# A change to a kernel

A Trainium2 kernel in Tile. Each change is traced through the code before it is run; then its result is given, and at the end why.

## The inputs

From the reference program:

~~~python
D_MODEL = 1024
BATCH = 1
SEQ = 256
DEPTH = 2
MIX_WIDTH = D_MODEL
MLA_HEADS = 8
MLA_V = (MIX_WIDTH // 2) // MLA_HEADS
MLA_NOPE = 64
MLA_ROPE = 32
MLA_Q_LORA = D_MODEL // 4
MLA_KV_LORA = D_MODEL // 8
FOX_HEADS = 8
FOX_HEAD_DIM = (MIX_WIDTH // 2) // FOX_HEADS
FOX_W = FOX_HEADS * FOX_HEAD_DIM
IN_SPLITS = (MLA_Q_LORA, MLA_KV_LORA, MLA_ROPE, FOX_W, FOX_W, FOX_W, FOX_HEADS)
IN_COLS = sum(IN_SPLITS)
Q_BLOCK = 128
ROPE_THETA = 10000.0
D_FF = D_MODEL * 7 // 2
N_EXPERTS = 8
TOP_K = 2
EPS = 1e-6
kernel_name = "hybrid_mla_fox_adaln_moe_trunk"
_drawn_inputs = setup_inputs
def setup_inputs(seed: int = 0) -> dict:
    key = jax.random.key(seed)
    ks = jax.random.split(key, 24)
    L, LD, LM = DEPTH, (DEPTH + 1) // 2, DEPTH // 2
    D, F, E = D_MODEL, D_FF, N_EXPERTS
    def nrm(k, shape, scale):
        return jax.random.normal(k, shape, jnp.float32) * scale
    def gain(k, shape):
        return 1.0 + 0.05 * jax.random.normal(k, shape, jnp.float32)
    positions = (jnp.arange(SEQ, dtype=jnp.int32)[None, :]
                 + jax.random.randint(ks[2], (BATCH, 1), 0, 1024, dtype=jnp.int32))
    return {
        "x": nrm(ks[0], (BATCH, SEQ, D), 1.0),
        "c": nrm(ks[1], (BATCH, D), 1.0),
        "positions": positions,
        "ada_w": nrm(ks[3], (L, D, 6 * D), 0.5 * D ** -0.5),
        "ada_b": nrm(ks[4], (L, 6 * D), 0.02),
        "attn_norm_g": gain(ks[5], (L, D)),
        "w_in": nrm(ks[6], (L, D, IN_COLS), D ** -0.5),
        "q_norm_g": gain(ks[7], (L, MLA_Q_LORA)),
        "w_uq": nrm(ks[8], (L, MLA_Q_LORA, MLA_HEADS * (MLA_NOPE + MLA_ROPE)), MLA_Q_LORA ** -0.5),
        "kv_norm_g": gain(ks[9], (L, MLA_KV_LORA)),
        "w_ukv": nrm(ks[10], (L, MLA_KV_LORA, MLA_HEADS * (MLA_NOPE + MLA_V)), MLA_KV_LORA ** -0.5),
        "fox_forget_b": jax.random.uniform(ks[11], (L, FOX_HEADS), jnp.float32, 1.0, 4.0),
        "mla_out_g": gain(ks[12], (L, MLA_HEADS * MLA_V)),
        "fox_out_g": gain(ks[13], (L, FOX_W)),
        "w_o": nrm(ks[14], (L, MIX_WIDTH, D), MIX_WIDTH ** -0.5),
        "ffn_norm_g": gain(ks[15], (L, D)),
        "dense_w_gate": nrm(ks[16], (LD, D, F), D ** -0.5),
        "dense_w_up": nrm(ks[17], (LD, D, F), D ** -0.5),
        "dense_w_down": nrm(ks[18], (LD, F, D), F ** -0.5),
        "router_w": nrm(ks[19], (LM, D, E), D ** -0.5),
        "moe_w_gate": nrm(ks[20], (LM, E, D, F), D ** -0.5),
        "moe_w_up": nrm(ks[21], (LM, E, D, F), D ** -0.5),
        "moe_w_down": nrm(ks[22], (LM, E, F, D), F ** -0.5),
        "final_norm_g": gain(ks[23], (D,)),
    }
def setup_inputs(seed=0):
    import zlib
    import numpy as np
    out = dict(_drawn_inputs(seed))
    spreads = {}
    factors = {'q_norm_g': 5.492, 'mla_out_g': 2.803, 'fox_out_g': 3.305}
    for name, (base, spread) in spreads.items():
        noise = np.random.default_rng([zlib.crc32(name.encode()), seed]).standard_normal(out[name].shape)
        drawn = base * np.exp(spread * noise) if base else spread * noise
        out[name] = __import__('jax').numpy.asarray(drawn.astype(out[name].dtype))
    for name, factor in factors.items():
        out[name] = (out[name] * factor).astype(out[name].dtype)
    return out
~~~

## The kernel

This version passes the check below. Parts that the changes do not touch are left out, as marked.

~~~python
import math
from collections import deque
from contextlib import ExitStack
from functools import partial
from itertools import islice
import numpy as np
import concourse.bass as bass
import concourse.tile as tile
from concourse import mybir
from concourse.bass import ds
from concourse._compat import with_exitstack
F32 = mybir.dt.float32
F32R = mybir.dt.float32r
BF16 = mybir.dt.bfloat16
I32 = mybir.dt.int32
U32 = mybir.dt.uint32
AF = mybir.ActivationFunctionType
ALU = mybir.AluOpType
AX = mybir.AxisListType
P = 128
D = 1024
KD = D // P
S = 256
NB = S // P
H = 8
HD = 64
ROPE = 32
FF = 3584
NF = FF // P
E = 8
CH = 7
FC = FF // CH
NFC = FC // P
DEPTH = 2
EPS = 1e-6
MLA_SCALE = 96.0 ** -0.5
FOX_SCALE = 0.125
NEG = -1.0e30
CAP = P
V_ADAB, V_ATTN, V_FFN, V_QN, V_KVN, V_OUT, V_FB = 0, 48, 56, 64, 66, 67, 75
V_LAYER = 76
C_ID, C_FREQ, C_PHASE, C_SIGN, C_TRI, C_ONES, C_MASK, C_IOTA = 0, 128, 129, 130, 132, 260, 388, 644
C_ALL = 772
RAW = 2048
RAW_BUFS = 8
SPLIT = 1024
GATES = (2, 5)
FIRST = (0, 0)
HELD = ((1, 2), (1, 5))
SPLIT_BUFS = 4
MORE_BUFS = 2
LAST = 2
NATURAL = ((0, 1), (2, 3), (4, 5), (6, 7))
PAIRS = ((0, 2), (1, 3), (4, 6), (5, 7))
AHEAD = (1, 2)
TWO_PI = 2.0 * math.pi
ROUND = 12582912.0
PI_IN = 3.1415925
def _two_pi_parts():
    a = np.float32(6.28125)
    b = np.float32(np.floor((TWO_PI - float(a)) * 2.0 ** 21) / 2.0 ** 21)
    c = np.float32(TWO_PI - float(a) - float(b))
    return float(a), float(b), float(c)
class Stream:
    def __init__(self, nc, sources, pieces, raw_pool, split_pool, fold):
        self.nc, self.sources, self.pieces = nc, sources, pieces
        self.raw_pool, self.split_pool, self.fold = raw_pool, split_pool, fold
        self.left = [0] * len(sources)
        for u, *_ in pieces:
            self.left[u] += 1
        self.raw, self.pool_of, self.bufs = {}, {}, RAW_BUFS
        self.loaded = self.oldest = self.next_prep = 0
        self.prepped = self.given = self.released = 0
        self.ready, self.late, self.late_by = [], [], 6
        self.turns, self.low_turns = ([(split_pool, tag, SPLIT_BUFS)] * SPLIT_BUFS for tag in ("whi", "wlo"))
        self.halves, self.held = [], {}
    def extend(self, raws, high=(), low=()):
        for place in raws:
            self.pool_of[self.loaded] = place
            self.bufs += 1
            self.load()
        self.turns += [(*place, 1) for place in high]
        self.low_turns += [(*place, 1) for place in low]
    def load(self, most=None):
        while self.oldest < len(self.sources) and not self.left[self.oldest]:
            self.raw.pop(self.oldest)
            self.oldest += 1
        while self.loaded < min(self.oldest + (most or self.bufs), len(self.sources)):
            src, n = self.sources[self.loaded]
            pool, tag = self.pool_of.setdefault(self.loaded, self.pool_of.get(self.loaded - self.bufs,
                                                                               (self.raw_pool, "raw")))
            t = pool.tile([P, RAW], F32, tag=tag, name=f"raw{self.loaded}")
            self.nc.sync.dma_start(t[:, :n], src)
            self.raw[self.loaded] = t
            self.loaded += 1
    def prep(self, lazy=False):
        u, o, what = self.pieces[self.next_prep]
        self.load()
        raw = self.raw[u][:, o:o + SPLIT]
        i = self.next_prep
        self.next_prep += 1
        if what is not None:
            done = self.fold(raw, *what)
            if done is not None and what[:2] in HELD:
                self.held[what[:2]] = done
            elif done is not None:
                self.late.append([done, self.late_by])
            self.used(u)
        else:
            hi = self.place(self.turns, f"w{i}")
            self.nc.scalar.activation(hi, raw, AF.Copy)
            if not lazy:
                self.rest(len(self.ready))
            self.ready.append([hi])
            self.halves.append((u, raw, self.ready[-1]))
            self.prepped += 1
    def place(self, turns, name):
        turns.append(turns.pop(0))
        pool, tag, bufs = turns[-1]
        return pool.tile([P, SPLIT], F32R, tag=tag, name=name, bufs=bufs)
    def rest(self, n=None):
        n = len(self.ready) if n is None else n
        while (len(self.ready) - len(self.halves) < n and
               self.prepped - len(self.halves) < self.released + len(self.low_turns)):
            u, raw, parts = self.halves.pop(0)
            parts.append(self.place(self.low_turns, "lo"))
            self.nc.vector.tensor_sub(parts[1], raw, parts[0].bitcast(F32))
            self.used(u)
    def used(self, u):
        self.left[u] -= 1
        self.load()
    def pump(self, most=None, need=0, lazy=False):
        n = 0
        while self.next_prep < len(self.pieces) and (most is None or n < most):
            if self.pieces[self.next_prep][2] is None:
                ahead = len(self.turns) - (self.prepped >= self.given + need)
                if self.prepped >= self.released + ahead:
                    break
            self.prep(lazy)
            n += 1
    def idle(self, most):
        self.released = self.given
        self.pump(most)
        self.settle()
    def settle(self, every=False):
        left = []
        for item in self.late:
            if every or item[1] <= 0:
                for put in item[0]() or ():
                    put()
            else:
                item[1] -= 1
                left.append(item)
        self.late = left
    def get(self, n=1):
        self.settle()
        self.released = self.given
        self.pump(need=n)
        self.rest(n)
        self.given += n
        got, self.ready = self.ready[:n], self.ready[n:]
        assert [len(parts) for parts in got] == [2] * n
        return got if n > 1 else got[0]
@with_exitstack
def trunk_kernel(ctx: ExitStack, tc: tile.TileContext, x, c, positions, w_early, w_moe, router_w,
                 vecs, ada_b, final_g, consts, out):
    nc = tc.nc
    keep = ctx.enter_context(tc.tile_pool(name="keep", bufs=1))
    raw_pool = ctx.enter_context(tc.tile_pool(name="raws", bufs=RAW_BUFS))
    split_pool = ctx.enter_context(tc.tile_pool(name="splits", bufs=SPLIT_BUFS))
    tiny = ctx.enter_context(tc.tile_pool(name="tiny", bufs=2))
    row_pool = ctx.enter_context(tc.tile_pool(name="rowp", bufs=1))
    acc_pool = ctx.enter_context(tc.tile_pool(name="accs", bufs=1))
    qkv_pool = ctx.enter_context(tc.tile_pool(name="qkv", bufs=1, reuse_waits="tile"))
    gate_end = ctx.enter_context(ExitStack())
    gate_pool = gate_end.enter_context(tc.tile_pool(name="gate", bufs=1))
    psum = ctx.enter_context(tc.tile_pool(name="psum", bufs=1, space=bass.MemoryType.PSUM))
    ctx.enter_context(tc.manual_schedule())
    def scratch(shape, dtype, name):
        return tiny.tile(shape, dtype, tag="w2", name=name, bufs=4)
    def bank(tag, shape, name):
        return psum.tile(shape, F32, tag=tag, name=name, bufs={"A": 4, "B": 2, "C": 2}[tag])
    c_sb = keep.tile([P, KD], F32, name="c_sb")
    c_line = acc_pool.tile([1, D], F32, tag="acc", name="c_line")
    cn = keep.tile([P, C_ALL], F32, name="cn")
    vc = keep.tile([P, DEPTH * V_LAYER], F32, name="vc")
    x_sb = keep.tile([P, NB, D], F32, name="x_sb")
    rw = keep.tile([P, KD * E + P - E], F32, name="rw")
    pos_i = keep.tile([P, S], I32, name="pos_i")
    mod = [keep.tile([P, 48], F32, name=f"mod{l}") for l in range(DEPTH)]
    rope_t = keep.tile([P, S], F32, name="rope_t")
    eps = keep.tile([P, 1], F32, name="eps")
    one = keep.tile([P, 1], F32, name="one")
# ... lines 194 to 206 left out
    def vec(l, at, n):
        return vc[:, l * V_LAYER + at:l * V_LAYER + at + n]
    rows = {}
    def row(src, name, pool, at=0, n=D):
        t = pool.tile([P, n], F32, name=name)
        nc.gpsimd.dma_start(t, bass.AP(tensor=src.tensor, offset=src.offset + at, ap=[[0, P], [1, n]]))
        return t
    c_act = keep.tile([P, KD], F32, name="c_act")
# ... lines 215 to 218 left out
    def fold(w, l, section, k):
# ... lines 220 to 226 left out
        if section not in GATES:
            nc.vector.tensor_tensor_reduce(out=w, in0=w, in1=c_row, scale=1.0,
                                           scalar=vec(l, V_ADAB + section * KD + k, 1), op0=ALU.mult,
                                           op1=ALU.add, accum_out=mod[l][:, section * KD + k:section * KD + k + 1])
            return None
        if k == 0:
            tag = "c_row" if (l, section) == HELD[-1] else "acc"
            accs[l, section] = acc_pool.tile([P, D], F32, tag=tag, name="acc")
            nc.vector.tensor_scalar(accs[l, section], w, c_act[:, k:k + 1], None, ALU.mult)
        else:
            acc = accs[l, section]
            nc.vector.scalar_tensor_tensor(acc, w, c_act[:, k:k + 1], acc, ALU.mult, ALU.add)
        if k < KD - 1:
            return None
        def done():
            def add(hf, ps):
                g = rows[l, section][:, hf * 512:hf * 512 + 512]
                nc.vector.tensor_add(g, g, ps)
            for hf in range(2):
                ps = bank(fold_bank[0], [P, 512], "ps_fold")
                nc.tensor.matmul(ps, ones, accs[l, section][:, hf * 512:hf * 512 + 512], start=True, stop=True)
                yield partial(add, hf, ps)
        return done
    sources, pieces = [], []
    def unit(src, parts):
        n = SPLIT * len(parts)
        sources.append((bass.AP(tensor=src[0].tensor, offset=src[0].offset + src[1], ap=[[n, P], [1, n]]), n))
        for i, y in enumerate(parts):
            place[y] = (len(sources) - 1, i * SPLIT)
        return P * n
    place = {}
    order = early_order()
    at = 0
    for parts in early_units():
        at += unit((w_early, at), parts)
    at = {}
# ... lines 263 to 272 left out
    for y in order:
        pieces.append((*place[y], y[1:] if y[0] == "ada" else None))
    ws = Stream(nc, sources, pieces, raw_pool, split_pool, fold)
    halves = (slice(0, 512), slice(512, 1024))
    def mm3(out_, lh, ll, rh, rl, start, stop):
        nc.tensor.matmul(out_, lh, rh, start=start, stop=False)
        nc.tensor.matmul(out_, lh, rl, start=False, stop=False)
        nc.tensor.matmul(out_, ll, rh, start=False, stop=stop)
    def square_sum(src, dst):
        j = scratch([P, 512], BF16, "junk")
        nc.scalar.activation(j, src, AF.Square, accum_out=dst)
    def row_r(ss, n, name, between=None):
        r = tiny.tile([P, 1], F32, name="r_" + name, bufs=4)
        part = eps
        for i in range(ss.shape[1] - 1):
            m = tiny.tile([P, 1], F32, name="rs_m", bufs=4)
            nc.vector.scalar_tensor_tensor(m, ss[:, i:i + 1], 1.0 / n, part, ALU.mult, ALU.add)
            part = m
        if between:
            between()
        nc.scalar.activation(r, ss[:, -1:], AF.Ln, scale=1.0 / n, bias=part)
        nc.scalar.activation(r, r, AF.Exp, scale=-0.5)
        return r
    def diag(r):
        dg = tiny.tile([P, P], F32, name="diag", bufs=4)
        nc.vector.tensor_scalar(dg, ident, r, None, ALU.mult)
        return dg
    def turned(src, b, dg, ps, pairs=NATURAL):
        for pair in pairs[:len(ps)]:
            for k in pair:
                nc.tensor.matmul(ps[k // 2][:, k % 2, b * P:(b + 1) * P], src[:, b, k * P:(k + 1) * P], dg,
                                 start=True, stop=True)
    def turned_x():
        ps = [bank(tag, [P, 2, S], "ps_nt") for tag in "CCBB"]
        for b in range(NB):
            ss = tiny.tile([P, 2], F32, name="ss", bufs=4)
            for hf in range(2):
                square_sum(x_sb[:, b, hf * 512:hf * 512 + 512], ss[:, hf:hf + 1])
            turned(x_sb, b, diag(row_r(ss, D, "x")), ps)
        return ps
    def scale_of(l, at_g, section, pool, name):
        a = pool.tile([P, KD], F32, name=name)
        nc.vector.scalar_tensor_tensor(a, mod[l][:, section * 8:section * 8 + 8], 1.0,
                                       vec(l, at_g, KD), ALU.add, ALU.mult)
        return a
    def split(hi, lo, src):
        nc.scalar.activation(hi, src, AF.Copy)
        nc.vector.tensor_sub(lo, src, hi.bitcast(F32))
# ... lines 321 to 335 left out
    def first_modulated_T(ps, hi, lo, steps):
        a = tiny.tile([P, KD], F32, name="a_col")
# ... lines 338 to 352 left out
    def close(l, section, acc, parts, n, table=None, spare=None, pairs=PAIRS, early=0):
        ps = [bank(tag, [P, 2, S], "ps_nt") for tag in ("BCBC" if pairs is PAIRS else "BBCC")]
        rs, dg = [], []
        for b in range(NB):
            ss = tiny.tile([P, 2], F32, name="ss", bufs=4)
            for j in range(0 if b else early):
                for c in halves:
                    parts(j, b, c)
            for i, c in enumerate(halves):
                for j in range(0 if b else early, n):
                    parts(j, b, c)
                t = scratch([P, 512], F32, "gated")
                nc.vector.tensor_mul(t, acc[b][i], rows[l, section][:, c])
                nc.vector.tensor_add(x_sb[:, b, c], x_sb[:, b, c], t)
                square_sum(x_sb[:, b, c], ss[:, i:i + 1])
                if b and not i:
                    dg.append(diag(rs[0]))
            rs.append(row_r(ss, D, "x", ws.rest if b else None))
        dg.append(diag(rs[1]))
        if table:
            nc.scalar.preload_act_table_set(table)
        sums = ws.held.pop(spare)() if spare else iter(())
        bank_was, fold_bank[0] = fold_bank[0], "A"
        for b in range(NB):
            turned(x_sb, b, dg[b], ps, pairs)
            for put in islice(sums, 1):
                ws.late.append([partial(tuple, (put,)), 2])
        fold_bank[0] = bank_was
        return ps, rs
# ... lines 382 to 396 left out
    def column_products(hT_hi, hT_lo, ps):
        hi, lo = (x.rearrange("p (k m) -> p k m", k=KD) for x in ws.get())
        for k in range(KD):
            mm3(ps, hi[:, k], lo[:, k], hT_hi[:, k], hT_lo[:, k], k == 0, k == KD - 1)
# ... lines 401 to 417 left out
    def mixer(l, pool, ps_x, loads=None, steps=None):
        hT_hi = pool.tile([P, KD, S], F32R, tag="hi8", name="hT_hi")
        hT_lo = pool.tile([P, KD, S], F32R, tag="lo8", name="hT_lo")
# ... lines 421 to 424 left out
        def project(ps):
            column_products(hT_hi, hT_lo, ps)
            after()
        aside = []
        def after():
            ws.idle(2)
            for steps in aside:
                next(steps, None)
        ps_q = bank("A", [P, 2, S], "ps_q")
        ps_k = bank("A", [P, S], "ps_k")
        ps_g = bank("C", [P, S], "ps_g")
        low = [ps_q[:, 0], ps_k, ps_q[:, 1]]
        sq = pool.tile([P, 3, S], F32, tag="sq", name="sq", bufs=1)
        fq = qkv_pool.tile([P, H, S], F32, tag="q", name="fq")
        fk = qkv_pool.tile([P, H, S], F32, tag="k", name="fk")
        nc.gpsimd.memset(fq[64:96], 1.0)
        nc.gpsimd.memset(fk[64:96], 0.0)
        rot = pool.tile([P, S], F32, name="rot")
        cq_hi = pool.tile([P, 3, S], F32R, name="cq_hi")
        cq_lo = pool.tile([P, 3, S], F32R, name="cq_lo")
        def forget():
            def head_rows(name):
                return pool.tile([P, 3 * P], F32, tag="pr", name=name, bufs=3)[0:8, 0:S]
# ... lines 448 to 466 left out
        def norm_low_rank():
# ... lines 468 to 473 left out
            r = pool.tile([P, 2, S], F32, name="r_lr")
# ... lines 475 to 478 left out
            cf = pool.tile([P, 3, S], F32, tag="sq", name="cf", bufs=1)
            for m in range(3):
                nc.vector.scalar_tensor_tensor(cf[:, m], low[m],
                                               vec(l, V_QN + m, 1), r[:, m // 2], ALU.mult, ALU.mult)
            yield
            split(cq_hi, cq_lo, cf)
        first_products(hT_hi, hT_lo, (ps_g, low[0]), *(((range(KD - 1), (KD - 1,)), True) if steps else ()))
        after()
        aside.append(forget())
        for m in range(3):
            if m:
                project(low[m])
            else:
                after()
            nc.scalar.activation(sq[:, m], low[m], AF.Square)
        aside.append(norm_low_rank())
        for dst in (fq, fk):
# ... lines 496 to 502 left out
        sums = pool.tile([P, 2, NB, H], F32, name="sums")
        heads = [(1, h) for h in range(H)] + [(0, h) for h in range(H)]
        prob, probT, o_ps = {}, {}, {}
        def score(g, h):
# ... lines 507 to 510 left out
            sm = pool.tile([P, 3 * P], F32, name="sm", bufs=2)
            mx = tiny.tile([P, NB], F32, name="mx", bufs=3)
            pr = pool.tile([P, 3 * P], F32, tag="pr", name="pr", bufs=3)
# ... lines 514 to 520 left out
        v = qkv_pool.tile([P, 2, NB, 512], F32, tag="v", name="v")
# ... lines 522 to 537 left out
        def latent():
            nonlocal q, k
            ws.rest()
            q = qkv_pool.tile([P, H, S], F32, tag="q", name="q")
            k = qkv_pool.tile([P, H, S], F32, tag="k", name="k")
# ... lines 543 to 576 left out
        onT_hi = pool.tile([P, KD, S], F32R, tag="hi8", name="onT_hi")
        onT_lo = pool.tile([P, KD, S], F32R, tag="lo8", name="onT_lo")
        def turn(g, h):
            pr = prob.pop((g, h))
            ps = bank("B", [P, 3 * P], "ps_t")
            for i in range(3):
                nc.tensor.transpose(ps[:, i * P:(i + 1) * P], pr[:, i * P:(i + 1) * P], ident)
            pt = pool.tile([P, 3 * P], F32, name="pt", bufs=2)
            nc.scalar.activation(pt, ps, AF.Copy)
            probT[g, h] = pt
        def weigh(g, h):
            if h == 0:
                o_ps[g] = [bank("C", [P, 512], "ps_o") for _ in range(NB)]
            pt = probT.pop((g, h))
            d = slice(h * HD, min(h + 2, H) * HD)
            nc.tensor.matmul(o_ps[g][0][:, d], pt[:, 0:P], v[:, g, 0, d], start=True, stop=True)
            nc.tensor.matmul(o_ps[g][1][:, d], pt[:, P:2 * P], v[:, g, 0, d], start=True, stop=False)
            nc.tensor.matmul(o_ps[g][1][:, d], pt[:, 2 * P:], v[:, g, 1, d], start=False, stop=True)
        o_sb, o_dg = {}, {}
        def group_sums(g):
            rec = pool.tile([P, NB, H], F32, name="rec", bufs=2)
            nc.vector.reciprocal(rec, sums[:, g])
            o_sb[g] = pool.tile([P, NB, 512], F32, name="o_sb")
# ... lines 600 to 604 left out
            for b in range(NB):
                ss = tiny.tile([P, 1], F32, name="ss_o", bufs=4)
                square_sum(o_sb[g][:, b], ss)
                o_dg[g].append(diag(row_r(ss, 512, "o")))
        def group_T(g, between=None):
            ps = [bank("A" if g else "B", [P, 2, S], "ps_nt") for _ in range(2)]
            for b in range(NB):
                turned(o_sb[g], b, o_dg[g][b], ps)
            def high(kk, j):
                i = 4 * g + 2 * kk + j
                nc.scalar.activation(onT_hi[:, i], ps[kk][:, j], AF.Copy, scale=vec(l, V_OUT + i, 1))
            def low(kk, j):
                i = 4 * g + 2 * kk + j
                nc.vector.scalar_tensor_tensor(onT_lo[:, i], ps[kk][:, j], vec(l, V_OUT + i, 1),
                                               onT_hi[:, i].bitcast(F32), ALU.mult, ALU.subtract)
            for kk in range(2):
                for j in range(2):
                    high(kk, j)
                for j in range(2):
                    low(kk, j)
                    if between and not kk + j:
                        between()
        acc = []
        def out_part(kd, w, b, c, start, stop):
            hi, lo = w
            t = slice(b * P, (b + 1) * P)
            mm3(acc[b][c.start // 512], onT_hi[:, kd, t], onT_lo[:, kd, t], hi[:, c], lo[:, c], start, stop)
        def out_first(kd):
            if not acc:
                acc.extend([bank("A", [P, 512], "ps_w") for _ in range(2)] for _ in range(NB))
            w = ws.get()
            for b in range(NB):
                for hf in range(2):
                    out_part(kd, w, b, halves[hf], kd == 4, False)
        n = len(heads)
        for i in range(len(AHEAD), n + 3):
# ... lines 641 to 648 left out
            if i >= 3:
# ... lines 650 to 652 left out
                if l and i == n + 2:
                    ws.extend([(qkv_pool, "v")])
            if l and i == n - 1:
                ws.extend([(qkv_pool, "q"), (qkv_pool, "k")])
            if i == 13:
                group_T(1)
# ... lines 659 to 668 left out
        ws.pump(2, need=2)
        return close(l, 2, acc, lambda i, b, c: out_part(4 - LAST + i, last[i], b, c, False, i == LAST - 1), LAST,
                     "silu_and_others" if l == 0 else None, pairs=NATURAL if l else PAIRS)
    def dense(l, pool, ps_x):
        hT_hi = pool.tile([P, KD, S], F32R, name="dT_hi")
        hT_lo = pool.tile([P, KD, S], F32R, name="dT_lo")
        modulated_T(l, V_FFN, 4, 3, ps_x, hT_hi, hT_lo)
        acc = [[bank("A", [P, 512], "ps_d") for _ in range(2)] for _ in range(NB)]
        fold_bank[0] = "C"
        gs = {}
        def down(j, w, b, c):
            t = slice(b * P, (b + 1) * P)
            mm3(acc[b][c.start // 512], gs[j][0][:, t], gs[j][1][:, t], w[0][:, c], w[1][:, c], j == 0, j == NF - 1)
        for j in range(NF):
            if j:
# ... lines 684 to 700 left out
            s = pool.tile([P, S], F32, name="silu", bufs=2)
            nc.scalar.activation(s, ps[0], AF.Silu)
            nc.vector.tensor_mul(s, s, ps[1])
            g_hi = pool.tile([P, S], F32R, name="dg_hi", bufs=LAST + 1)
            g_lo = pool.tile([P, S], F32R, name="dg_lo", bufs=LAST + 1)
# ... lines 706 to 709 left out
        ws.pump(1, need=2)
        nc.scalar.preload_act_table_set("natural_log_exp_and_others")
        fold_bank[0] = "B"
        return close(l, 5, acc, lambda i, b, c: down(NF - LAST + i, last[i], b, c), LAST, spare=(1, 2), early=LAST - 1)
    def experts(l, outer, ps_x, rs):
        a = scale_of(l, V_FFN, 4, outer, "a_moe")
        xn = [outer.tile([P, NB, D], BF16, name=f"xn{i}") for i in range(3)]
        ident16 = outer.tile([P, P], BF16, name="ident16")
        tri16 = outer.tile([P, P], BF16, name="tri16")
        ones16 = outer.tile([P, P], BF16, name="ones16")
        for dst, src in ((ident16, ident), (tri16, tri), (ones16, ones)):
            nc.gpsimd.tensor_copy(dst, src)
        posm = outer.tile([P, NB, E], F32, name="posm")
        gates = outer.tile([P, NB, E], F32, name="gates")
        most = outer.tile([P, 1], I32, name="most")
        def shift_col(k):
            return mod[l][:, 24 + k:25 + k]
        back, xe = {}, {}
        def pick(e):
            pk = outer.tile([P, NB, CAP], BF16, name="pick")
            for b in range(NB):
                nc.vector.tensor_scalar(pk[:, b], iota, posm[:, b, e:e + 1], None, ALU.is_equal)
            xe[e] = []
            yield pk
            ps = bank("B", [P, S], "ps_b")
            for b in range(NB):
                nc.tensor.matmul(ps[:, b * P:(b + 1) * P], pk[:, b], ident16, start=True, stop=True)
            bt = outer.tile([P, S], F32R if e + 1 < E else F32, tag="back", name="back", bufs=2)
            nc.scalar.activation(bt, ps, AF.Copy)
            back[e] = bt
            yield pk
        with tc.tile_pool(name="route", bufs=1, reuse_waits="tile") as pool:
            hT = pool.tile([P, KD, S], F32, name="rT")
            rest = [pool.tile([P, D], F32, name="rest", bufs=2) for _ in range(NB)]
            nc.scalar.activation(xn[0][:, 0], x_sb[:, 0], AF.Copy, scale=rs[0])
            for k in range(KD):
                if k % 4 < 2:
                    nc.vector.tensor_scalar(hT[:, k], ps_x[k // 2][:, k % 2], a[:, k:k + 1],
                                            shift_col(k), ALU.mult, ALU.add)
                else:
                    nc.scalar.activation(hT[:, k], ps_x[k // 2][:, k % 2], AF.Identity,
                                         scale=a[:, k:k + 1], bias=shift_col(k))
            nc.scalar.activation(xn[0][:, 1], x_sb[:, 1], AF.Copy, scale=rs[1])
            for b in range(NB):
                nc.vector.scalar_tensor_tensor(rest[b], x_sb[:, b], rs[b], xn[0][:, b], ALU.mult,
                                               ALU.subtract)
                nc.scalar.activation(xn[1][:, b], rest[b], AF.Copy)
            ps = bank("A", [P, NB, P], "ps_r")
            for b in range(NB):
                for k in range(KD):
                    nc.tensor.matmul(ps[:, b], hT[:, k, b * P:(b + 1) * P], rw[:, k * E:k * E + P],
                                     start=(k == 0), stop=(k == KD - 1))
            fold_bank[0] = "C"
            puts = list(ws.held.pop((l, 5))())
            lg = pool.tile([P, NB, E], F32, name="lg")
            top = pool.tile([P, NB, E], F32, name="top")
            ix = pool.tile([P, NB, E], U32, name="ix")
            ixf = pool.tile([P, NB, 2], F32, name="ixf")
            w = outer.tile([P, 4, NB], F32, name="w")
            oh = outer.tile([P, 2, NB, E], F32, name="oh")
            sel = pool.tile([P, NB, E], BF16, name="sel")
            nc.vector.tensor_copy(lg, ps[:, :, 0:E])
            for b in range(NB):
                nc.vector.max_with_indices(top[:, b], ix[:, b], lg[:, b])
            nc.vector.tensor_copy(ixf, ix[:, :, 0:2])
            nc.vector.tensor_sub(w[:, 0], top[:, :, 1], top[:, :, 0])
            nc.scalar.activation(w[:, 1], w[:, 0], AF.Exp)
            nc.scalar.preload_act_table_set("silu_and_others")
            ws.released = ws.given
            ws.pump(1, lazy=True)
            for j in range(2):
                nc.vector.tensor_tensor(oh[:, j], iota[:, None, 0:E].to_broadcast([P, NB, E]),
                                        ixf[:, :, j:j + 1].to_broadcast([P, NB, E]), ALU.is_equal)
            nc.vector.tensor_add(sel, oh[:, 0], oh[:, 1])
            ps_p = bank("A", [P, 3, E], "ps_p")
            nc.tensor.matmul(ps_p[:, 0], tri16, sel[:, 0], start=True, stop=True)
            nc.tensor.matmul(ps_p[:, 1], ones16, sel[:, 0], start=True, stop=False)
            nc.tensor.matmul(ps_p[:, 1], tri16, sel[:, 1], start=False, stop=True)
            nc.tensor.matmul(ps_p[:, 2], ones16, sel[:, 0], start=True, stop=False)
            nc.tensor.matmul(ps_p[:, 2], ones16, sel[:, 1], start=False, stop=True)
            nc.vector.tensor_reduce(most, ps_p[:, 2], axis=AX.X, op=ALU.max)
            nc.vector.scalar_tensor_tensor(posm, ps_p[:, 0:2], 1.0, sel, ALU.add, ALU.mult)
            nc.vector.tensor_scalar(posm, posm, -1.0, None, ALU.add)
            picked = pick(0)
            pk = next(picked)
            def gating():
                nc.vector.tensor_scalar(w[:, 2], w[:, 1], 1.0, None, ALU.add)
                nc.vector.reciprocal(w[:, 2], w[:, 2])
                nc.vector.tensor_mul(w[:, 3], w[:, 1], w[:, 2])
                of = outer.tile([P, 2, NB, E], F32, name="of")
                for j in range(2):
                    nc.vector.tensor_tensor(of[:, j], oh[:, j],
                                            w[:, 2 + j, :, None].to_broadcast([P, NB, E]), ALU.mult)
                nc.vector.tensor_add(gates, of[:, 0], of[:, 1])
            overflow(l, hT, posm, gating, gates, most, [put.args[-1] for put in puts])
            ws.pump(2, lazy=True)
            for c in range(0, D, 256):
                if c == 512:
                    ws.rest(2)
                for b in range(NB):
                    nc.vector.tensor_sub(xn[2][:, b, c:c + 256], rest[b][:, c:c + 256], xn[1][:, b, c:c + 256])
        with tc.tile_pool(name="moe", bufs=1, reuse_waits="tile") as pool:
            def gather(e, pk):
                for k0 in range(0, KD, 2):
                    hi = pool.tile([P, 2, CAP], F32R, name=f"xe_hi{k0}")
                    lo = pool.tile([P, 2, CAP], F32R, name=f"xe_lo{k0}")
                    ps = bank("B", [P, 2, CAP], "ps_g")
                    for j in range(2):
                        n = 0
                        for part in xn:
                            for b in range(NB):
                                nc.tensor.matmul(ps[:, j], part[:, b, (k0 + j) * P:(k0 + j + 1) * P],
                                                 pk[:, b], start=(n == 0), stop=(n == 5))
                                n += 1
                    hf = scratch([P, 2, CAP], F32, "hf")
                    for j in range(2):
                        k = k0 + j
                        nc.scalar.activation(hf[:, j], ps[:, j], AF.Identity, scale=a[:, k:k + 1],
                                             bias=shift_col(k))
                    split(hi, lo, hf)
                    xe[e] += [(hi[:, j], lo[:, j]) for j in range(2)]
                    yield
            def wide(e, ps):
                for k in range(KD):
                    xe_hi, xe_lo = xe[e][k]
                    c = halves[k % 2]
                    if k % 2 == 0:
                        hi, lo = ws.get()
                    for lh, w in ((xe_hi, hi), (xe_hi, lo), (xe_lo, hi)):
                        nc.tensor.matmul(ps, lh, w[:, c], start=(k == 0 and lh is xe_hi and w is hi),
                                         stop=(k == KD - 1 and lh is xe_lo))
                    yield k
            y_ps, jobs = {}, deque()
            def step():
                job = jobs.popleft() if jobs else None
                if job is not None:
                    job()
            def turn(pend):
                e, ch, act = pend
                g = []
                yield e, ch, g
                if (e, ch) == (E - 1, CH - 1):
                    groups = [(f, f + 2, [pool.tile([P, 2, CAP], F32R, name=f"xe_{w}{f}")
                                          for w in ("hi", "lo")]) for f in range(0, NFC, 2)]
                else:
                    groups = [(0, NFC, [pool.tile([P, NFC, CAP], F32R, name=f"g_{w}") for w in ("hi", "lo")])]
                for f0, f1, (hi, lo) in groups:
                    n = f1 - f0
                    ps = bank("B", [P, n, P], "ps_gt")
                    for i in range(n):
                        nc.tensor.transpose(ps[:, i], act[:, (f0 + i) * P:(f0 + i + 1) * P], ident)
                    split(hi[:, :n], lo[:, :n], ps)
                    g += [(hi[:, i], lo[:, i]) for i in range(n)]
                    yield
            def down(pend):
                e, ch, g = pend
                if ch == 0:
                    y_ps[e] = [bank("C", [P, 512], "ps_y") for _ in range(2)]
                for f in range(NFC):
                    hi, lo = ws.get()
                    g_hi, g_lo = g[f]
                    last = ch == CH - 1 and f == NFC - 1
                    steps = [(hf, lh, w) for lh, w in ((g_hi, hi), (g_hi, lo), (g_lo, hi)) for hf in range(2)]
                    if last:
                        steps.sort(key=lambda s: s[0])
                    for hf, lh, w in steps:
                        nc.tensor.matmul(y_ps[e][hf], lh, w[:, hf * 512:(hf + 1) * 512],
                                         start=(ch == 0 and f == 0 and lh is g_hi and w is hi),
                                         stop=(last and lh is g_lo))
                    yield f
                    step()
            def finish(e):
                bt = back.pop(e)
                y = {}
                def gated(hf):
                    y[hf] = [scratch([P, 512], F32, "yt")]
                    nc.vector.tensor_mul(y[hf][0], y_ps[e][hf], rows[l, 5][:, hf * 512:hf * 512 + 512])
                def high(hf):
                    y[hf].append(scratch([P, 512], F32R, "y_hi"))
                    nc.scalar.activation(y[hf][1], y[hf][0], AF.Copy)
                def low(hf):
                    y[hf].append(scratch([P, 512], F32R, "y_lo"))
                    nc.vector.tensor_sub(y[hf][2], y[hf][0], y[hf][1].bitcast(F32))
                def scatter(b, hf):
                    ps = bank("B", [P, 512], "ps_sc")
                    t = slice(b * P, (b + 1) * P)
                    nc.tensor.matmul(ps, bt[:, t], y[hf][1], start=True, stop=False)
                    nc.tensor.matmul(ps, bt[:, t], y[hf][2], start=False, stop=True)
                    xs = x_sb[:, b, hf * 512:hf * 512 + 512]
                    nc.vector.scalar_tensor_tensor(xs, ps, gates[:, b, e:e + 1], xs, ALU.mult, ALU.add)
                steps = [[partial(f, hf) for f in (gated, high, low)] +
                         [partial(scatter, b, hf) for b in range(NB)] for hf in range(2)]
                (g0, h0, l0, *s0), (g1, h1, l1, *s1) = steps
                return [job for part in ((g0, h0), (l0, g1), s0[:1], s0[1:], (h1,), (l1,), s1[:1], s1[1:])
                        for job in (*part, None)]
            def last_rows(e, fg):
# ... lines 906 to 911 left out
                for b in range(NB):
                    ss = tiny.tile([P, 2], F32, name="ss", bufs=4)
# ... lines 914 to 931 left out
            for e in range(E):
                for ch in range(CH):
# ... lines 934 to 941 left out
                    act = pool.tile([P, FC], F32, name="act")
# ... lines 943 to 956 left out
                    def product():
                        if parts:
                            c = parts.popleft()
                            nc.vector.tensor_mul(act[:, c], act[:, c], pu[:, c])
# ... lines 961 to 973 left out
                    if ch == 0 and e:
                        jobs.extend(finish(e - 1))
                    if ch == CH - 2 and e + 1 < E:
                        pk = next(picked)
# ... lines 978 to 982 left out
            fg = raw_pool.tile([P, RAW], F32, tag="raw", name="fg")[:, :D]
# ... lines 984 to 987 left out
    def overflow(l, hT, posm, gating, gates, most, late):
        n = nc.values_load(most[0:1, 0:1], min_val=0, max_val=S)
        with tc.If(n > CAP):
            gating()
            more = scratch([P, NB, E], F32, "more")
            nc.vector.scalar_tensor_tensor(more, posm, float(CAP), gates, ALU.is_ge, ALU.mult)
            wall = w_moe.rearrange("(e n) -> e n", e=E)
            def rows_of(e, o, n_):
                return wall[ds(e, 1), o:o + P * n_].rearrange("a (p n) -> p (a n)", p=P)
            with tc.For_i(0, E, 1) as e:
                acc = [[bank("A", [P, 512], "ps_oa") for _ in range(2)] for _ in range(NB)]
                for ch in range(CH):
                    src, o = {}, ch * MOE_CHUNK
                    for parts in moe_units(0, ch):
                        n_ = SPLIT * len(parts)
                        for i, y in enumerate(parts):
                            src[y[0], y[3]] = rows_of(e, o, n_)[:, i * SPLIT:(i + 1) * SPLIT]
                        o += P * n_
                    for f in range(NFC):
                        c = slice(f * P, (f + 1) * P)
                        ps = bank("B", [P, 2, S], "ps_og")
                        for i, g in enumerate("gu"):
                            w = acc_pool.tile([P, KD, P], F32, tag=("c_row", "acc")[i], name=f"o{g}")
                            for k in range(KD):
                                nc.sync.dma_start(w[:, k], src[g, k // 2][:, halves[k % 2]][:, c])
                            for k in range(KD):
                                nc.tensor.matmul(ps[:, i], w[:, k], hT[:, k], start=(k == 0),
                                                 stop=(k == KD - 1))
                        s = scratch([P, S], F32, "osilu")
                        nc.scalar.activation(s, ps[:, 0], AF.Silu)
                        nc.vector.tensor_mul(s, s, ps[:, 1])
                        w = acc_pool.tile([P, D], F32, tag="c_row", name="od")
                        nc.sync.dma_start(w, src["d", f])
                        for hf in range(2):
                            for b in range(NB):
                                nc.tensor.matmul(acc[b][hf], s[:, b * P:(b + 1) * P],
                                                 w[:, hf * 512:(hf + 1) * 512],
                                                 start=(ch == 0 and f == 0),
                                                 stop=(ch == CH - 1 and f == NFC - 1))
                for b in range(NB):
                    for hf in range(2):
                        t = scratch([P, 512], F32, "ogated")
                        nc.vector.tensor_add(t, late[hf], rows[l, 5][:, hf * 512:hf * 512 + 512])
                        nc.vector.tensor_mul(t, acc[b][hf], t)
                        xs = x_sb[:, b, hf * 512:hf * 512 + 512]
                        nc.vector.scalar_tensor_tensor(xs, t, more[:, b, ds(e, 1)], xs, ALU.mult,
                                                       ALU.add)
    def gate_row(l, section):
        pool = gate_pool if section == 2 else row_pool
        rows[l, section] = pool.tile([P, D], F32, tag=f"gate{section}", name=f"gate{section}_{l}")
        nc.sync.dma_start(rows[l, section],
                          bass.AP(tensor=ada_b.tensor, offset=ada_b.offset + l * 6 * D + section * D,
                                  ap=[[0, P], [1, D]]))
    nc.sync.dma_start(vc, vecs)
    ws.load(1)
    nc.sync.dma_start(x_sb, x.rearrange("(b p) d -> p b d", p=P))
    ws.load()
    c_row = acc_pool.tile([P, D], F32, name="c_row")
    c_wide = row_pool.tile([P, KD, P], F32, tag="gate5", name="c_wide")
    every = tiny.tile([1, P], F32, tag="diag", name="every", bufs=4)
    nc.gpsimd.memset(every, 1.0)
    nc.gpsimd.memset(c_wide, 0.0)
    nc.vector.tensor_copy(c_wide[:, :, 0:1], c_act.rearrange("p (k o) -> p k o", o=1))
    for hf in range(2):
        ps = bank("A", [P, 512], "ps_c")
        c = slice(hf * 512, hf * 512 + 512)
        nc.tensor.matmul(ps, every, c_line[:, c], start=True, stop=True)
        nc.scalar.activation(c_row[:, c], ps, AF.Copy)
    rope_table()
    nc.scalar.preload_act_table_set("natural_log_exp_and_others")
    ws.pump(2)
    ps_x = turned_x()
    def bring(n, rest):
        ws.pump(n)
        ws.rest()
        if rest:
            rest()
    def bring_last(rest):
        nc.sync.dma_start(cn[:, C_TRI:], consts[:, C_TRI:])
        rest()
        ws.pump(3)
    steps = [(2, partial(bring, n)) for n in (2, 4, 5)] + [(1, partial(bring, 2)), (1, bring_last)]
    def more_loads():
        nc.sync.dma_start(rw[:, :KD * E], router_w.rearrange("p k e -> p (k e)"))
        gate_row(0, 2)
        gate_row(0, 5)
    with tc.tile_pool(name="mix0", bufs=1, reuse_waits="tile") as pool:
        ps_x, _ = mixer(0, pool, ps_x, more_loads, steps)
    gate_row(1, 2)
    with tc.tile_pool(name="ffn0", bufs=1, reuse_waits="tile") as pool:
        ps_x, _ = dense(0, pool, ps_x)
    gate_row(1, 5)
    with tc.tile_pool(name="mix1", bufs=1, reuse_waits="tile") as pool:
        ps_x, rs = mixer(1, pool, ps_x)
    gate_end.close()
    more_raws = ctx.enter_context(tc.tile_pool(name="raws2", bufs=MORE_BUFS, reuse_waits="tile"))
    ws.extend([(more_raws, "raw")] * MORE_BUFS, [(acc_pool, "c_row")], [(acc_pool, "acc")])
    with tc.tile_pool(name="ffn1", bufs=1, reuse_waits="tile") as outer:
        experts(1, outer, ps_x, rs)
def woven(pieces, folds):
    out, n = [], 0
    for i, x in enumerate(pieces):
        out.append(x)
        upto = (i + 1) * len(folds) // len(pieces)
        out += folds[n:upto]
        n = upto
    return out
def ada(l, *sections):
    return [("ada", l, s, k) for s in sections for k in range(KD)]
def early_order():
    order = [("ada", 0, s, k) for k in range(KD) for s in (1, 0)]
    order[14:] = [("ada", 0, 0, KD - 1), ("in", 0, 0, 0), ("ada", 0, 1, KD - 1)]
    order.insert(10, ("in", 0, 0, 3))
    for l in range(DEPTH):
        into = [("in", l, u, m) for u, m in [(0, 3)] + [(u, m) for u in range(4) for m in range(3 + (u > 0))]]
        into = [y for y in into if y not in order]
        low = [("uq", l, 0), ("uq", l, 1), ("ukv", l)]
        wo = [("wo", l, k) for k in (4, 5, 6, 7, 0, 1, 2, 3)]
        if l == 0:
            order += into[:2] + woven(into[2:], ada(0, 4) + ada(0, 3)[:2]) + low + ada(0, 2) + wo[:4] + ada(0, 3)[2:] + wo[4:]
            ffn = []
            for j in range(NF):
                ffn += [("dg", j), ("du", j)]
                if 0 < j < NF - LAST + 1:
                    ffn.append(("dd", j - 1))
            order += woven(ffn, ada(0, 5) + ada(1, 2, 4, 1, 0, 3))
            order += [("dd", NF - LAST + i) for i in range(LAST)]
        else:
            order += into[:4] + woven(into[4:], ada(1, 5)) + low + wo
    return order
def early_units():
    units, half = [], {}
    alone = (("ukv", 0), ("ukv", 1), ("in", 0, 0, 3), ("in", 0, 0, 0), ("ada", 0, 0, KD - 1), ("ada", 0, 1, KD - 1))
    for x in early_order():
        kind = x[0] == "ada"
        if x in alone:
            units.append([x])
        elif kind in half:
            half.pop(kind).append(x)
        else:
            units.append([x])
            half[kind] = units[-1]
    return units
def moe_units(e, ch):
    g, u = ([(w, e, ch, k) for k in range(KD // 2)] for w in "gu")
    d = [("d", e, ch, f) for f in range(NFC)]
    return [w[i:i + 2] for w in (g, u, d) for i in range(0, len(w), 2)]
def moe_order():
    order, prev = [], []
    for e in range(E):
        for ch in range(CH):
            order += [(w, e, ch, k) for w in "gu" for k in range(KD // 2)] + prev
            prev = [("d", e, ch, f) for f in range(NFC)]
    return order + prev
MOE_CHUNK = P * (2 * KD * FC + NFC * D)
def lay_out(inputs):
    f = {k: np.asarray(v) for k, v in inputs.items()}
    def stationary(w):
        k, n = w.shape
        return w.reshape(k // P, P, n // P, P).transpose(2, 1, 0, 3)
    def moving(w):
        k, n = w.shape
        return w.reshape(k // P, P, n)
    part = {}
    for l in range(DEPTH):
        a = f["ada_w"][l].reshape(P, KD, 6, D)
        for _, _, s, k in ada(l, *range(6)):
            part["ada", l, s, k] = (a[:, k, s] if s in GATES else
                                    a[:, :, s, k * P:(k + 1) * P] if (l, s) == FIRST else
                                    a[:, :, s, k * P:(k + 1) * P].transpose(2, 0, 1).reshape(P, D))
        w = f["w_in"][l]
        kr = w[:, 384:416]
        misc = np.concatenate([w[:, 1952:1960], np.zeros((D, 56), w.dtype), kr, kr[:, 16:], kr[:, :16]], 1)
        for u, x in enumerate((np.concatenate([w[:, :384], misc], 1), w[:, 416:928], w[:, 928:1440])):
            for m, y in enumerate(stationary(x)):
# ... lines 1163 to 1185 left out
    def joined(units):
        return np.concatenate([np.concatenate([part[x].reshape(P, -1) for x in u], 1).reshape(-1)
                               for u in units])
    w_early = joined(early_units())
    w_moe = joined([u for e in range(E) for ch in range(CH) for u in moe_units(e, ch)])
    def col(a):
        return a.reshape(-1, P).T
# ... lines 1193 to 1209 left out
    cn[64:, C_FREQ] = np.tile(freq, 4)
# ... lines 1211 to 1219 left out
def kernel(**inputs):
# ... lines 1221 to 1225 left out
    for name, a in lay_out(inputs).items():
        a = np.ascontiguousarray(a)
        arrays[f"in_{name}_dram"] = a
        args.append(nc.dram_tensor(f"in_{name}_dram", a.shape, mybir.dt.from_np(a.dtype),
                                   kind="ExternalInput").ap())
    args.append(nc.dram_tensor("out_0_dram", (S, D), F32, kind="ExternalOutput").ap())
# ... lines 1232 to 1236 left out
~~~

## The check

Each version is built for the chip and then run in the instruction-level simulator with its race detector on. The run must end, and the outputs must be finite and agree with the reference within bounds. A version can fail by a data race, a semaphore race, a deadlock, NaN or inf, wrong values, a read of memory that it has not written, or a refusal by the build. The simulator fills memory that was never written with NaN and refuses most reads of bytes that still belong to an earlier tile. Tile gives a tile its slot at its first write; tiles of one tag take their slots in the order in which the code first writes them, while other ready work may be reordered; a deadlock over slots is found when the kernel is built. The race detector takes semaphore waits and drains, with what follows from them, as order. Queue order serves between TensorE's matmuls and transposes, except in the row-tile case below; on another engine it does not order a compute instruction's write after an earlier compute instruction's read, whatever the distance. It also counts as data races, when nothing orders them, two engines on one PSUM bank and 32-partition quadrant, reads included; two matmuls from different row tiles of one tiling mode into one bank and quadrant; and two Pool instructions in which different Q7 cores both read or both write the same 16 partitions, the cores being counted from each operand's start partition. A wait on an engine's compute instruction covers its earlier compute instructions. Most reads of SBUF or PSUM bytes last written under another tensor's name are refused, padding included.

## Change 1, to the kernel above

~~~diff
--- before.py
+++ after.py
@@ -74,13 +74,14 @@
         self.ready, self.late, self.late_by = [], [], 6
         self.turns, self.low_turns = ([(split_pool, tag, SPLIT_BUFS)] * SPLIT_BUFS for tag in ("whi", "wlo"))
         self.halves, self.held = [], {}
-    def extend(self, raws, high=(), low=()):
+    def extend(self, raws):
         for place in raws:
             self.pool_of[self.loaded] = place
             self.bufs += 1
             self.load()
-        self.turns += [(*place, 1) for place in high]
-        self.low_turns += [(*place, 1) for place in low]
+    def widen(self, high, low):
+        self.turns[:0] = [(*place, 1) for place in high]
+        self.low_turns[:0] = [(*place, 1) for place in low]
     def load(self, most=None):
         while self.oldest < len(self.sources) and not self.left[self.oldest]:
             self.raw.pop(self.oldest)
@@ -802,6 +803,7 @@
                                             w[:, 2 + j, :, None].to_broadcast([P, NB, E]), ALU.mult)
                 nc.vector.tensor_add(gates, of[:, 0], of[:, 1])
             overflow(l, hT, posm, gating, gates, most, [put.args[-1] for put in puts])
+            ws.widen([(acc_pool, "c_row")], [(acc_pool, "acc")])
             ws.pump(2, lazy=True)
             for c in range(0, D, 256):
                 if c == 512:
@@ -1081,7 +1083,7 @@
         ps_x, rs = mixer(1, pool, ps_x)
     gate_end.close()
     more_raws = ctx.enter_context(tc.tile_pool(name="raws2", bufs=MORE_BUFS, reuse_waits="tile"))
-    ws.extend([(more_raws, "raw")] * MORE_BUFS, [(acc_pool, "c_row")], [(acc_pool, "acc")])
+    ws.extend([(more_raws, "raw")] * MORE_BUFS)
     with tc.tile_pool(name="ffn1", bufs=1, reuse_waits="tile") as outer:
         experts(1, outer, ps_x, rs)
 def woven(pieces, folds):
~~~

### Trace

1. Hunks, in order.
 - Hunk 1: `extend` loses `high` and `low` and now touches only `pool_of`, `bufs` and loads. New `widen` inserts one-buffer entries at the front of `turns` and `low_turns`.
 - Hunk 2: inside `experts`, after `overflow(...)` and before `ws.pump(2, lazy=True)`, `widen` adds tag `c_row` for high halves and tag `acc` for low halves, both in `acc_pool`.
 - Hunk 3: the call before `experts` passes only the raw places. No shape, PSUM bank or pool is new.

2. Does any caller still pass the removed arguments? The printed calls are `ws.extend([(qkv_pool, "v")])`, `ws.extend([(qkv_pool, "q"), (qkv_pool, "k")])` and the edited one, each with one list. Each `widen` entry becomes `(acc_pool, "c_row", 1)`, the three fields that `pool, tag, bufs = turns[-1]` unpacks.

3. How many pieces are prepared when `experts` starts? Lines 659 to 668 are partly unseen. `ws.pump(2, need=2)` ends the mixer. If the two last weights were given just before, released = given-2. With 4 turns, ahead is 4 until prepped = given+2, then 3, so the pump stops at given+2. Let g be that given. The ring then reads [a,b,c,d]: a and b belong to the final output products, c and d are ready.

4. First pump in `experts`: `ws.released = ws.given`, then `ws.pump(1, lazy=True)`. Before the change turns = 5, ahead = 4, and 2 < 4 gives one piece in a. Now turns = 4, ahead = 3, and 2 < 3 gives the same piece in a. Ring: [b,c,d,a]. Had prepped already been g+3, the pump would do nothing and the next one would make the difference up, so no count breaks.

5. After `widen` the ring is [c_row,b,c,d,a]. `ws.pump(2, lazy=True)`: ahead = 4, 3 < 4 prepares one piece in c_row; then 4 >= 4 stops. Ring: [b,c,d,a,c_row]. The former code would have put this piece in b and the following one in c_row. Is anything overwritten early now? The next place takes b, given already, then c, which waits until c's piece is given, so the ring remains oldest first.

6. Low halves. The ready pieces c and d have theirs by the end of `close`; the two lazy pieces do not. At `c == 512`, `ws.rest(2)` sees 4 ready minus 2 halves = 2, and does nothing. First `get`: 4 >= 4 means no prep, one piece with two parts is returned, and the assert holds. Second `get`: released = g+1, ahead = 4, prepped g+4 < g+5, so `prep` puts a high half in b and calls `rest(3)`. Low ring [acc,a,b,c,d] gives acc and a to the two pending pieces; their count g+2, then g+3, is below released+5 = g+6. Low b follows, then c once its piece is given. Middle and last trips merely rotate five entries against five in the cap.

7. Who owns the c_row slot before the new first write? First `c_row` itself, then `accs[1,5]` by `tag = "c_row" if (l, section) == HELD[-1] else "acc"`. Its last readers are the two matmuls run by `list(ws.held.pop((l, 5))())`, traced before `overflow`. The next owners are `og` and `od` within `tc.If(n > CAP)`. The call to `widen` follows that block in the code, and `c_row` is placed nowhere before it.

8. Can the scalar write into c_row race with the conditional's DMA or matmuls? It is a new tile of that tag, so the tag's previous tile must be released first, a release that depends on all its accessors; the `If` is scheduled as one discrete unit. The earlier accesses lie behind this write in program order, so no cycle of waits forms. The low write into `acc` is later still; its previous users are `accs[1,2]`, consumed in `dense`'s close, and `ou`.

9. Is the operand legal? `pool.tile([P, SPLIT], F32R, tag=tag, ...)` is 1024 x 4 = 4096 bytes per partition, the size of `c_row`, `acc`, `og` and `od`; no space grows. ScalarE writes the high half and VectorE reads it back through `bitcast(F32)`, just as for the split slots. The whole [P, SPLIT] is written before `wide` reads it, so no foreign or unwritten bytes are exposed.

10. Could the moved first use stall? ScalarE waits on the conditional it has already passed. `hT` and `late` in `overflow` are untouched, and the raw ring sees the same number of `used` calls, so its loads keep pace.

11. Weighing: no fault was met. The riskiest new access is the high half in c_row directly after `overflow`; its order is closed by tag `c_row` with bufs 1 and the placing of `ws.widen(...)` below the `overflow(...)` line. The remaining doubt is the unseen end of the mixer and Tile's release across the conditional. The forecast is a pass.

Verdict before the run: it passes the check (chance of passing: 88 in 100).

### Result

The version passed the check.

## Why change 1 passed

A near version deadlocked:

~~~text
DeadlockException: Deadlock detected!
Tile raw133_6831 (needed by I-6832, InstDMACopy from kernel.py::93) is waiting for a slot of tag 'raw' of pool 'raws' (bufs=8); all of that tag's slots are held by raw121_4619, raw122_4673, raw123_4794, raw124_4938, raw127_5172, raw129_5232, raw130_5284, raw131_5352.
Tile w238_6765 (needed by I-6766, InstActivation from kernel.py::111) is waiting for a slot of tag 'whi' of pool 'splits' (bufs=4); all of that tag's slots are held by w234_5280, w235_5286, w236_5458, w237_6763.
[cut]
~~~

From that version to this one:

~~~diff
--- before.py
+++ after.py
@@ -49,5 +49,5 @@
 HELD = ((1, 2), (1, 5))
 SPLIT_BUFS = 4
-MORE_BUFS = 1
+MORE_BUFS = 2
 LAST = 2
 NATURAL = ((0, 1), (2, 3), (4, 5), (6, 7))
@@ -75,11 +75,12 @@
         self.turns, self.low_turns = ([(split_pool, tag, SPLIT_BUFS)] * SPLIT_BUFS for tag in ("whi", "wlo"))
         self.halves, self.held = [], {}
-    def extend(self, raws, high=(), low=()):
+    def extend(self, raws):
         for place in raws:
             self.pool_of[self.loaded] = place
             self.bufs += 1
             self.load()
-        self.turns += [(*place, 1) for place in high]
-        self.low_turns += [(*place, 1) for place in low]
+    def widen(self, high, low):
+        self.turns[:0] = [(*place, 1) for place in high]
+        self.low_turns[:0] = [(*place, 1) for place in low]
     def load(self, most=None):
         while self.oldest < len(self.sources) and not self.left[self.oldest]:
@@ -803,4 +804,5 @@
                 nc.vector.tensor_add(gates, of[:, 0], of[:, 1])
             overflow(l, hT, posm, gating, gates, most, [put.args[-1] for put in puts])
+            ws.widen([(acc_pool, "c_row")], [(acc_pool, "acc")])
             ws.pump(2, lazy=True)
             for c in range(0, D, 256):
@@ -1082,6 +1084,5 @@
     gate_end.close()
     more_raws = ctx.enter_context(tc.tile_pool(name="raws2", bufs=MORE_BUFS, reuse_waits="tile"))
-    ms = ctx.enter_context(tc.tile_pool(name="ms", bufs=1, reuse_waits="tile"))
-    ws.extend([(more_raws, "raw")] * MORE_BUFS, [(ms, "s1"), (acc_pool, "c_row"), (acc_pool, "acc")])
+    ws.extend([(more_raws, "raw")] * MORE_BUFS)
     with tc.tile_pool(name="ffn1", bufs=1, reuse_waits="tile") as outer:
         experts(1, outer, ps_x, rs)
~~~

The easiest place to break is `ws.pump(2, lazy=True)` in `experts`, which runs before any `get` there. Write g for the given count, a to d for the four `whi` slots. The counts of step 3, which rest in part on left-out lines, give two ready pieces in c and d and the `pump(1, lazy=True)` piece in a. `self.turns[:0] = ...` then puts `c_row` first, so the next piece goes there; `ahead` is 5 - 1 = 4 and the pump stops at g+4.

The near version appended three places before `experts`: ring [a,b,c,d,`s1`,`c_row`,`acc`], `ahead` 7 - 1 = 6. The lazy pumps prepared three pieces: w236 in a, w237 in b, w238 in c, where w234 was still unread. The message lists exactly w234, w235, w236 and w237 as holders. Likely w238's activation stood on ScalarE ahead of the activations in `gather`, which w234's matmuls need; the message does not name that pair. The wait of raw133 is probably a consequence.

The rule comes from the code and the message: the cap counts all places, but the ring decides which slot comes next, so it must come free without code that is queued behind the new write. Before change 1 `c_row` was appended too, but five entries gave a cap of 4, so the pump ended at b.

On a chip. No chip run of this version is shown, and a pass in the simulator leaves that open.

The trace in hindsight. Step 5 decided it, with the counts of steps 3 and 4. One comparison in step 5 is false: "the following one in c_row". The earlier ring after its piece in b was [c,d,c_row,a,b], so the following piece went to c and `c_row` came two later; in the near version too c came next after b, and there the larger cap let the pump reach it. Step 6's "five in the cap" holds for the low halves it treats, but not for high halves: with five entries and `prepped >= given + need`, `ahead` is 4; only the low cap is 5. Step 3 rested on left-out lines; the near message, with w234 and w235 followed by w236, agrees with it. The pass settles, for the build and the paths that were run, the doubts about the mixer's end and the slot release across the conditional.

To carry over. When places are added to a rotating slot list whose run-ahead cap grows with its length, place the next few pieces by hand and check that each slot's old reader does not need code issued later; where the entries are inserted matters as much as how many.
